# A change to a kernel

A Trainium2 kernel in raw Bass. Each change is traced through the code before it is run; then its result is given, and at the end why.

## The inputs

From the reference program:

~~~python
D_MODEL = 1024
BATCH = 1
SEQ = 1024
DEPTH = 2
GRID_W = 64
RET_HEADS = 4
RET_DK = 128
RET_DV = 128
RET_CHUNK = 128
NA_HEADS = 8
NA_DH = 64
NA_KH = 8
NA_KW = 16
GQA_HEADS = 8
GQA_KV_HEADS = 2
GQA_DH = 64
Q_BLOCK = 128
ROPE_THETA = 10000.0
RMS_EPS = 1e-6
LN_EPS = 1e-5
RET_W = RET_HEADS * RET_DV
NA_W = NA_HEADS * NA_DH
GQA_W = GQA_HEADS * GQA_DH
GQA_KV_W = GQA_KV_HEADS * GQA_DH
IN_SEGMENTS = (
    ("ret_q", RET_HEADS * RET_DK, False),
    ("ret_k", RET_HEADS * RET_DK, False),
    ("ret_v", RET_W, True),
    ("ret_z", RET_W, False),
    ("na_q", NA_W, False),
    ("na_k", NA_W, False),
    ("na_v", NA_W, True),
    ("na_z", NA_W, False),
    ("gqa_q", GQA_W, False),
    ("gqa_k", GQA_KV_W, False),
    ("gqa_v", GQA_KV_W, True),
    ("gqa_z", GQA_W, False),
    ("gate_a", D_MODEL, False),
    ("gate_b", D_MODEL, False),
    ("gate_c", D_MODEL, False),
)
D_IN = sum(s for _, s, _ in IN_SEGMENTS)
def setup_inputs(seed: int = 0) -> dict:
    key = jax.random.key(seed)
    ks = jax.random.split(key, 16)
    beta = (8.0 * DEPTH) ** -0.25
    x = jax.random.normal(ks[0], (BATCH, SEQ, D_MODEL), jnp.float32)
    seg_keys = jax.random.split(ks[1], len(IN_SEGMENTS))
    parts = [_dense(sk, (DEPTH, D_MODEL, size), D_MODEL, beta if is_v else 1.0)
             for sk, (_, size, is_v) in zip(seg_keys, IN_SEGMENTS)]
    w_in = jnp.concatenate(parts, axis=-1)
    eps = 2.0 ** (-5.0 - jnp.arange(RET_HEADS, dtype=jnp.float32))
    theta0 = jnp.log((1.0 - eps) / eps)
    ret_theta_fwd = theta0[None] + 0.1 * jax.random.normal(ks[2], (DEPTH, RET_HEADS), jnp.float32)
    ret_theta_bwd = theta0[None] + 0.1 * jax.random.normal(ks[3], (DEPTH, RET_HEADS), jnp.float32)
    ret_gn_gain = 1.0 + 0.02 * jax.random.normal(ks[4], (DEPTH, RET_W), jnp.float32)
    na_rpb = 0.02 * jax.random.normal(ks[5], (DEPTH, NA_HEADS, 2 * NA_KH - 1, 2 * NA_KW - 1), jnp.float32)
    gqa_q_norm = 1.0 + 0.02 * jax.random.normal(ks[6], (DEPTH, GQA_DH), jnp.float32)
    gqa_k_norm = 1.0 + 0.02 * jax.random.normal(ks[7], (DEPTH, GQA_DH), jnp.float32)
    w_branch_a = _dense(ks[8], (DEPTH, RET_W, D_MODEL), RET_W, beta)
    w_branch_b = _dense(ks[9], (DEPTH, NA_W, D_MODEL), NA_W, beta)
    w_branch_c = _dense(ks[10], (DEPTH, GQA_W, D_MODEL), GQA_W, beta)
    w_out = _dense(ks[11], (DEPTH, D_MODEL, D_MODEL), D_MODEL, beta)
    ln_gain = 1.0 + 0.02 * jax.random.normal(ks[12], (DEPTH, D_MODEL), jnp.float32)
    ln_bias = 0.02 * jax.random.normal(ks[13], (DEPTH, D_MODEL), jnp.float32)
    return {"x": x, "w_in": w_in, "ret_theta_fwd": ret_theta_fwd, "ret_theta_bwd": ret_theta_bwd,
            "ret_gn_gain": ret_gn_gain, "na_rpb": na_rpb, "gqa_q_norm": gqa_q_norm,
            "gqa_k_norm": gqa_k_norm, "w_branch_a": w_branch_a, "w_branch_b": w_branch_b,
            "w_branch_c": w_branch_c, "w_out": w_out, "ln_gain": ln_gain, "ln_bias": ln_bias}
def setup_inputs(seed=0):
    import zlib
    import numpy as np
    out = dict(_drawn_inputs(seed))
    spreads = {}
    factors = {'ret_theta_fwd': 22.408,
     'ret_gn_gain': 21.75,
     'na_rpb': 36.422,
     'gqa_q_norm': 8.0,
     'gqa_k_norm': 8.0,
     'w_branch_b': 8.0,
     'w_branch_c': 8.0}
    for name, (base, spread) in spreads.items():
        noise = np.random.default_rng([zlib.crc32(name.encode()), seed]).standard_normal(out[name].shape)
        drawn = base * np.exp(spread * noise) if base else spread * noise
        out[name] = __import__('jax').numpy.asarray(drawn.astype(out[name].dtype))
    for name, factor in factors.items():
        out[name] = (out[name] * factor).astype(out[name].dtype)
    return out
~~~

## The kernel

This version passes the check below. Parts that the changes do not touch are left out, as marked.

~~~python
import math
from contextlib import ExitStack
import concourse.bass as bass
from concourse import mybir
F32 = mybir.dt.float32
F32R = mybir.dt.float32r
BF16 = mybir.dt.bfloat16
ALU = mybir.AluOpType
ACT = mybir.ActivationFunctionType
AX = mybir.AxisListType
P = 128
BANK = 512
D_MODEL, SEQ, DEPTH = 1024, 1024, 2
NT = SEQ // P
NF = D_MODEL // P
GRID_W, NA_KH, NA_KW, NA_HEADS, DH = 64, 8, 16, 8, 64
RET_HEADS, DK, CHUNK = 4, 128, 128
KV_HEADS = 2
BR = 512
NB = BR // P
RPB_H, RPB_W = 2 * NA_KH - 1, 2 * NA_KW - 1
PAD_W = 2 * GRID_W - 1
REL_ROWS = 14
NEG = -1.0e30
ALPHA = (2.0 * DEPTH) ** 0.25
LN_EPS, RMS_EPS = 1e-5, 1e-6
RING = 4
COL, _at = {}, 0
for _name, _size in (("rq", 512), ("rk", 512), ("rv", 512), ("rz", 512), ("nq", 512), ("nk", 512), ("nv", 512),
                     ("nz", 512), ("cq", 512), ("ckv", 256), ("cz", 512), ("ga", 1024), ("gb", 1024), ("gc", 1024)):
    COL[_name] = _at
    _at += _size
BLOCKS = []
def _block(name, weight, col, ncol, kt, reader):
    BLOCKS.append((name, weight, col, ncol, kt, reader))
def _branch_end(m, z, gate, wb):
    _block(z, "w_in", COL[z], 512, NF, "act")
    for f in range(2):
        _block(f"{gate}{f}", "w_in", COL[gate] + f * BANK, BANK, NF, "act")
        _block(f"{wb}{f}", wb, f * BANK, BANK, NB, "dve")
for _n in ("nq", "nk", "nv"):
    _block(_n, "w_in", COL[_n], 512, NF, "act")
_branch_end(0, "nz", "gb", "w_b")
for _n in ("rq", "rk", "rv"):
    _block(_n, "w_in", COL[_n], 512, NF, "act")
_branch_end(1, "rz", "ga", "w_a")
_block("cq", "w_in", COL["cq"], 512, NF, "act")
_block("ckv", "w_in", COL["ckv"], 256, NF, "act")
_branch_end(2, "cz", "gc", "w_c")
for _f in range(2):
    _block(f"out{_f}", "w_out", _f * BANK, BANK, NF, "dve")
INDEX = {b[0]: i for i, b in enumerate(BLOCKS)}
CHUNKS = [(i, k) for i, b in enumerate(BLOCKS) for k in range(b[4])]
FIRST_CHUNK = [sum(b[4] for b in BLOCKS[:i]) for i in range(len(BLOCKS) + 1)]
def reads_before(block, reader):
    return 8 * sum(b[5] == reader for b in BLOCKS[:block])
BRANCH = (("nz", "gb", "w_b"), ("rz", "ga", "w_a"), ("cz", "gc", "w_c"))
TURN_X, TURN_O, TURN_Y = 0, (8, 16, 24), 32
TURNS = 40
def na_keys(qt):
    i = qt
    first = min(max(2 * i - NA_KH // 2, 0), SEQ // GRID_W - NA_KH)
    rows = NA_KH + (1 if 2 <= i <= NT - 3 else 0)
    return first * GRID_W, rows * GRID_W, first - 2 * i + NA_KH - 1 - 1
class Steps:
    def __init__(self, eng, sem):
        self.eng, self.sem, self.n = eng, sem, 0
    def done(self, ins):
        self.n += 1
        ins.then_inc(self.sem, 1)
    def wait(self):
        self.eng.wait_ge(self.sem, self.n)
def hybrid_encoder(nc, x, w_in, theta_f, theta_b, gn_gain, rpb, q_norm, k_norm, w_a, w_b, w_c, w_out,
                   ln_g, ln_b, c_ident, c_rope, c_axial, c_pos, c_edge, c_band, out):
    xcur = nc.dram_tensor("xcur", (SEQ, D_MODEL), F32, kind="Internal").ap()
    ysum = nc.dram_tensor("ysum", (SEQ, D_MODEL), F32, kind="Internal").ap()
    skew = nc.dram_tensor("skew", (DEPTH, NA_HEADS * RPB_H, GRID_W * PAD_W), F32, kind="Internal").ap()
# ... lines 78 to 83 left out
    with ExitStack() as ctx:
        def sb(name, shape, dt=F32):
            return ctx.enter_context(nc.sbuf_tensor(name, shape, dt))
        def sem(name):
            return ctx.enter_context(nc.semaphore(name))
# ... lines 89 to 94 left out
        work = sb("work", [P, 3 * NB * SEQ + 9472])
        ident = sb("ident", [P, P])
# ... lines 97 to 99 left out
        ps = ctx.enter_context(nc.psum_tensor("ps", [P, 8 * BANK], F32))
        def bank(u, n=1):
            return ps[:, u * BANK:(u + n) * BANK]
        LEN = NB * SEQ
        buf_a = work[:, 0:LEN].rearrange("p (c s) -> p c s", c=NB)
        buf_b = work[:, LEN:2 * LEN].rearrange("p (c s) -> p c s", c=NB)
        buf_c = work[:, 2 * LEN:3 * LEN].rearrange("p (c s) -> p c s", c=NB)
        REST = 3 * LEN
        def rest(a, n):
            return work[:, REST + a:REST + a + n]
        def rowtile(buf, t):
            return buf[:, :, t * P:(t + 1) * P]
        def heads64(buf, t):
            return rowtile(buf, t).rearrange("p c (g d) -> p c g d", d=DH)
        used = [0]
        def take(n):
            used[0] += n
            return small[:, used[0] - n:used[0]]
# ... lines 118 to 129 left out
        rstd = take(80)
        sumsq = take(80)
# ... lines 132 to 147 left out
        read_act = sem("read_act")
# ... lines 149 to 152 left out
        gated = sem("gated")
# ... lines 154 to 158 left out
        attn = []
# ... lines 160 to 182 left out
        ss_made = sem("ss_made")
        rms_made = sem("rms_made")
        kst_made = sem("kst_made")
        kt_full = sem("kt_full")
        kt_read = sem("kt_read")
# ... lines 188 to 195 left out
        dve_step = sem("dve_step")
# ... lines 197 to 222 left out
        g_p = [rest(0, 1024), rest(1024, 1024)]
        g_pt = [rest(2048, 1024), rest(3072, 1024)]
        q_stage = [rest(4096 + 1024 * s, 1024).rearrange("p (h w d) -> p h w d", h=8, w=2) for s in range(2)]
        k_stage = rest(6144, BANK)
        g_tmp = [rest(6656, 640), rest(7296, 640)]
        axial = rest(7936, 512).rearrange("p (t w d) -> p t w d", t=NT, w=2)
        qk_gain = rest(8448, 128)
        ckv = work[:, LEN:LEN + NT * 256].rearrange("p (t n) -> p t n", t=NT)
        k_stack = oT[:, 0]
# ... lines 232 to 235 left out
        def _(pe):
            def product(b):
                name, _, _, ncol, kt, _ = BLOCKS[b]
                by_channel = name in ("nq", "nk")
                for k in range(kt):
                    n = FIRST_CHUNK[b] + k
                    pe.wait_ge(w_ready, n + 1)
                    s = n % RING
                    for u in range(8):
                        if k == 0:
                            bank_free(b, u)
                        if by_channel:
                            c, half = u // 2, u % 2
                            tok = slice(half * BANK, (half + 1) * BANK)
                            cols = slice(c * P, (c + 1) * P)
                            dst = bank(u)
                            pe.matmul(dst, w_hi[:, s, cols], xT_hi[:, k, tok], start=k == 0, stop=False)
                            pe.matmul(dst, w_hi[:, s, cols], xT_lo[:, k, tok], start=False, stop=False)
                            mm = pe.matmul(dst, w_lo[:, s, cols], xT_hi[:, k, tok], start=False, stop=k == kt - 1)
                        else:
                            tok = slice(u * P, (u + 1) * P)
                            if name[:2] == "w_":
                                hi, lo = oT[:, 0, k, tok], oT[:, 1, k, tok]
                            else:
                                hi, lo = xT_hi[:, k, tok], xT_lo[:, k, tok]
                            dst = bank(u)[:, 0:ncol]
                            pe.matmul(dst, hi, w_hi[:, s, 0:ncol], start=k == 0, stop=False)
                            pe.matmul(dst, hi, w_lo[:, s, 0:ncol], start=False, stop=False)
                            mm = pe.matmul(dst, lo, w_hi[:, s, 0:ncol], start=False, stop=k == kt - 1)
                        if k == kt - 1:
                            mm.then_inc(bank_full, 1)
                    if k < kt - 1:
                        mm.then_inc(w_used, 1)
            def banks_read(b):
                if reads_before(b, "act"):
                    pe.wait_ge(read_act, reads_before(b, "act"))
                if reads_before(b, "dve"):
                    pe.wait_ge(read_dve, reads_before(b, "dve"))
            def bank_free(b, u):
                name = BLOCKS[b][0]
                if name in ("nz", "cz", "rz", "nq", "out0"):
                    return
                prev = BLOCKS[b - 1]
                which = read_act if prev[5] == "act" else read_dve
                pe.wait_ge(which, reads_before(b - 1, prev[5]) + u + 1)
            def turn(first, width, source_ready, source):
                for t in range(NT):
                    source_ready(t)
                    if t >= 4:
                        pe.wait_ge(turn_lo, first + t - 3)
                    dst = bank(2 * (t % 4), 2)
                    for f in range(width):
                        mm = pe.transpose(dst[:, f * P:(f + 1) * P], source(t, f), ident[:])
                    mm.then_inc(turn_full, 1)
            def branch_end(m):
                z, gate, wb = BRANCH[m]
                product(INDEX[z])
                banks_read(INDEX[z] + 1)
                turn(TURN_O[m], NB, lambda t: pe.wait_ge(gated, 8 * m + t + 1), lambda t, f: buf_a[:, f, t * P:(t + 1) * P])
                for f in range(2):
                    if f == 0:
                        pe.wait_ge(turn_lo, TURN_O[m] + NT)
                    product(INDEX[f"{gate}{f}"])
                    product(INDEX[f"{wb}{f}"])
            def attention(a, scores, n_keys, v_tile, before_pv):
                sig = attn[a]
                events = [0]
                turned_at = {}
                def s_step(i):
                    scores(i)
                def t_step(i):
                    pe.wait_ge(sig["p_ready"], i + 1)
                    if events[0]:
                        pe.wait_ge(sig["pt_act"], events[0])
                        pe.wait_ge(sig["pt_dve"], events[0])
                    probs = (na_p, g_p)[a][i % 2]
                    n = n_keys(i)
                    for j in range((n + P - 1) // P):
                        w = min(P, n - j * P)
                        mm = pe.transpose(bank(4, 2)[0:w, j * P:(j + 1) * P], probs[:, j * P:j * P + w], ident[:])
                    mm.then_inc(sig["pt_full"], 1)
                    events[0] += 1
                    turned_at[i] = events[0]
                def q_step(qt):
                    pe.wait_ge(sig["q_staged"], qt + 1)
                    if events[0]:
                        pe.wait_ge(sig["pt_act"], events[0])
                        pe.wait_ge(sig["pt_dve"], events[0])
                    for h in range(8):
                        mm = pe.transpose(bank(4, 2)[:, h * P:(h + 1) * P],
                                          q_stage[qt % 2][:, h].rearrange("p w d -> p (w d)"), ident[:])
                    mm.then_inc(sig["pt_full"], 1)
                    events[0] += 1
                    q_turned[qt] = events[0]
                def v_step(i):
                    qt, h = i // 8, i % 8
                    pe.wait_ge(sig["pt_act"], turned_at[i])
                    pe.wait_ge(sig["pt_dve"], turned_at[i])
                    if h == 0 and qt >= 2:
                        pe.wait_ge(sig["o_norm"], qt - 1)
                    turned = (na_pt, g_pt)[a][i % 2]
                    n = n_keys(i)
                    steps = (n + P - 1) // P
                    for j in range(steps):
                        w = min(P, n - j * P)
                        probs = na_pt_tail[0:w] if w < P else turned[:, j * P:(j + 1) * P]
                        mm = pe.matmul(bank(6 + qt % 2)[:, h * DH:(h + 1) * DH], probs, v_tile(i, j)[0:w],
                                       start=j == 0, stop=j == steps - 1)
                    mm.then_inc(sig["pv_done"], 1)
                if a == 1:
                    q_step(0)
                s_step(0)
                s_step(1)
                for i in range(64):
                    t_step(i)
                    if a == 1 and i % 8 == 4 and i // 8 + 1 < NT:
                        q_step(i // 8 + 1)
                    if i + 2 < 64:
                        s_step(i + 2)
                    if i >= 1:
                        v_step(i - 1)
                v_step(63)
# ... lines 358 to 388 left out
            def retention():
                for c in range(NT):
                    pe.wait_ge(v_weighted, c + 1)
                    if c == 0:
                        pe.wait_ge(qk_roped, 2 * NT)
                    if c >= 2:
                        pe.wait_ge(kvf_read, c - 1)
                        pe.wait_ge(kvb_read, c - 1)
                    dst = bank(2 * (c % 2), 2).rearrange("p (h w e) -> p h w e", h=RET_HEADS, w=2)
                    for h in range(RET_HEADS):
                        mm = pe.matmul(dst[:, h], buf_b[:, h, c * P:(c + 1) * P], v_w[c % 2][:, :, h], start=True, stop=True)
                    mm.then_inc(kv_full, 1)
                for c in range(NT):
                    if c == 0:
                        pe.wait_ge(kvf_read, NT)
                        pe.wait_ge(kvb_read, NT)
                    else:
                        pe.wait_ge(rt_read, 2 * c)
                    for h in range(RET_HEADS):
                        pe.transpose(bank(0)[:, h * P:(h + 1) * P], buf_b[:, h, c * P:(c + 1) * P], ident[:])
                    for h in range(RET_HEADS):
                        mm = pe.transpose(bank(1)[:, h * P:(h + 1) * P], buf_a[:, h, c * P:(c + 1) * P], ident[:])
                    mm.then_inc(rt_full, 1)
                    pe.wait_ge(rt_read, 2 * c + 2)
                    if c >= 1:
                        pe.wait_ge(rs_ready, c)
                    for h in range(RET_HEADS):
                        mm = pe.matmul(bank(2)[:, h * P:(h + 1) * P], kT_c[:, h], qT_c[:, h], start=True, stop=True)
                    mm.then_inc(rs_full, 1)
                    if c == 0:
                        pe.wait_ge(states_made, 1)
                    else:
                        pe.wait_ge(rx_read, c)
                    dst = bank(4, 2).rearrange("p (h w e) -> p h w e", h=RET_HEADS, w=2)
                    for h in range(RET_HEADS):
                        if c == 0:
                            pe.matmul(dst[:, h, 1], qT_c[:, h], st_all[:, 7, h], start=True, stop=True)
                        elif c == NT - 1:
                            pe.matmul(dst[:, h, 0], qT_c[:, h], st_all[:, c - 1, h], start=True, stop=True)
                        else:
                            pe.matmul(dst[:, h], qT_c[:, h], st_all[:, c - 1:c + 8:8, h], start=True, stop=True)
                    pe.wait_ge(rs_ready, c + 1)
                    if c >= 1:
                        pe.wait_ge(ro_copied, c)
                    for h in range(RET_HEADS):
                        mm = pe.matmul(bank(6)[:, h * P:(h + 1) * P], sT_c[:, h * P:(h + 1) * P],
                                       buf_c[:, h, c * P:(c + 1) * P], start=True, stop=True)
                    mm.then_inc(ro_full, 1)
            pe.wait_ge(prep_landed, 16)
            pe.wait_ge(consts_made, 4)
            with pe.Fori(0, DEPTH) as layer:
                turn(TURN_X, NF, lambda t: pe.wait_ge(x_landed[t], 16), lambda t, f: rest_x[:, t, f * P:(f + 1) * P])
                pe.wait_ge(turn_lo, NT)
                for name in ("nq", "nk", "nv"):
                    product(INDEX[name])
                banks_read(INDEX["nv"] + 1)
                attention(0, na_scores, lambda i: na_keys(i // 8)[1],
                          lambda i, j: buf_c[:, (i % 8) // 2, (na_keys(i // 8)[0] // P + j) * P + (i % 2) * DH:
                                             (na_keys(i // 8)[0] // P + j) * P + (i % 2) * DH + DH], None)
                pe.wait_ge(attn[0]["o_norm"], NT)
                branch_end(0)
                for name in ("rq", "rk", "rv"):
                    product(INDEX[name])
                banks_read(INDEX["rv"] + 1)
                retention()
                pe.wait_ge(rx_read, NT)
                branch_end(1)
                for name in ("cq", "ckv"):
                    product(INDEX[name])
                banks_read(INDEX["ckv"] + 1)
                for t in range(NT):
                    pe.wait_ge(kst_made, t + 1)
                    if t >= 1:
                        pe.wait_ge(kt_read, t)
                    for g in range(4):
                        mm = pe.transpose(bank(0)[:, g * P:(g + 1) * P], k_stage[:, g * P:(g + 1) * P], ident[:])
                    mm.then_inc(kt_full, 1)
                pe.wait_ge(kt_read, NT)
                attention(1, gqa_scores, lambda i: SEQ,
                          lambda i, j: ckv[:, j, P + ((i % 8) // 4) * DH:P + ((i % 8) // 4) * DH + DH], None)
                pe.wait_ge(attn[1]["o_norm"], NT)
                branch_end(2)
                banks_read(INDEX["out0"])
                turn(TURN_Y, NF, lambda t: pe.wait_ge(y_part, 40 + t + 1), lambda t, f: rest_x[:, t, f * P:(f + 1) * P])
                pe.wait_ge(turn_lo, TURNS)
                for f in range(2):
# ... lines 475 to 478 left out
        def _(act):
            step = Steps(act, act_step)
            def read_block(name, dst, func=ACT.Copy, scale=1.0):
                b = INDEX[name]
                ncol = BLOCKS[b][3]
                for u in range(8):
                    act.wait_ge(bank_full, 8 * b + u + 1)
                    act.activation(dst(u), bank(u)[:, 0:ncol], func, scale=scale).then_inc(read_act, 1)
            def rows(buf):
                return lambda u: rowtile(buf, u)
            def turn_reads(first, width, dst):
                for t in range(NT):
                    act.wait_ge(turn_full, first + t + 1)
                    for half in range(width // 4):
                        ins = act.activation(dst[:, 4 * half:4 * half + 4, t * P:(t + 1) * P],
                                             bank(2 * (t % 4) + half).rearrange("p (f s) -> p f s", f=4), ACT.Copy)
                    ins.then_inc(turn_hi, 1)
            def branch_end(m):
                z, gate, wb = BRANCH[m]
                read_block(z, rows(buf_b), ACT.Silu)
                turn_reads(TURN_O[m], NB, oT[:, 0])
                for f in range(2):
                    b = INDEX[f"{gate}{f}"]
                    for u in range(8):
                        act.wait_ge(bank_full, 8 * b + u + 1)
                        if f == 1:
                            act.wait_ge(y_part, 16 * m + u + 1)
                        act.activation(rowtile(buf_c, u), bank(u), ACT.Sigmoid).then_inc(read_act, 1)
            def attention(a, n_keys):
                sig = attn[a]
                events = [0]
                def exps(i):
                    act.wait_ge(sig["neg_max"], i + 1)
                    if a == 0:
                        src = na_p[i % 2][:, 0:n_keys(i)]
                    else:
                        src = bank(2 * (i % 2), 2)
                        if i >= 2:
                            act.wait_ge(sig["pt_full"], turned_at[i - 2])
                    act.activation((na_p, g_p)[a][i % 2][:, 0:n_keys(i)], src, ACT.Exp, bias=neg_max[:, i % 2:i % 2 + 1],
                                   accum_out=row_sum[:, i:i + 1]).then_inc(sig["p_ready"], 1)
                def q_read(qt):
                    events[0] += 1
                    act.wait_ge(sig["pt_full"], events[0])
                    act.activation(q_stack[qt % 2][:, 0:4], bank(4).rearrange("p (h q) -> p h q", h=4),
                                   ACT.Copy).then_inc(sig["pt_act"], 1)
                turned_at = {}
                if a == 1:
                    q_read(0)
                exps(0)
                exps(1)
                for i in range(64):
                    events[0] += 1
                    turned_at[i] = events[0]
                    act.wait_ge(sig["pt_full"], events[0])
                    if i >= 2:
                        act.wait_ge(sig["pv_done"], i - 1)
                    act.activation((na_pt, g_pt)[a][i % 2][:, 0:BANK], bank(4), ACT.Copy).then_inc(sig["pt_act"], 1)
                    if a == 1 and i % 8 == 4 and i // 8 + 1 < NT:
                        q_read(i // 8 + 1)
                    if i + 2 < 64:
                        exps(i + 2)
# ... lines 541 to 548 left out
            with act.Fori(0, DEPTH) as layer:
# ... lines 550 to 584 left out
                act.wait_ge(y_part, 32)
                read_block("cq", rows(buf_a))
                read_block("ckv", lambda u: ckv[:, u])
                for t in range(NT):
                    act.wait_ge(kt_full, t + 1)
                    act.activation(k_stack[:, :, t * P:(t + 1) * P], bank(0).rearrange("p (g s) -> p g s", g=4),
                                   ACT.Copy).then_inc(kt_read, 1)
                attention(1, lambda i: SEQ)
                branch_end(2)
# ... lines 594 to 597 left out
        def _(dve):
            step = Steps(dve, dve_step)
            def turn_reads(first, width, dst, hi):
                for t in range(NT):
                    dve.wait_ge(turn_hi, first + t + 1)
                    for half in range(width // 4):
                        cols = (slice(None), slice(4 * half, 4 * half + 4), slice(t * P, (t + 1) * P))
                        ins = dve.tensor_tensor(dst[cols], bank(2 * (t % 4) + half).rearrange("p (f s) -> p f s", f=4),
                                                hi[cols].bitcast(F32), ALU.subtract)
                    ins.then_inc(turn_lo, 1)
            def branch_end(m):
                z, gate, wb = BRANCH[m]
                zb = reads_before(INDEX[z], "act")
                for t in range(NT):
                    dve.wait_ge(read_act, zb + t + 1)
                    dve.tensor_tensor(rowtile(buf_a, t), rowtile(buf_a, t), rowtile(buf_b, t), ALU.mult).then_inc(gated, 1)
                turn_reads(TURN_O[m], NB, oT[:, 1], oT[:, 0])
                for f in range(2):
                    b = INDEX[f"{wb}{f}"]
                    gates = reads_before(INDEX[f"{gate}{f}"], "act")
                    for u in range(8):
                        dve.wait_ge(bank_full, 8 * b + u + 1)
                        dve.wait_ge(read_act, gates + u + 1)
                        y = rest_x[:, u, f * BANK:(f + 1) * BANK]
                        y4 = y.rearrange("p (c s) -> p c s", c=4)
                        g = dve.tensor_tensor(y4, bank(u).rearrange("p (c s) -> p c s", c=4), rowtile(buf_c, u), ALU.mult)
                        g.then_inc(read_dve, 1)
                        if m == 0:
                            dve.wait_ge(read_dve, reads_before(b, "dve") + u + 1)
                            dve.sem_inc(y_part, 1)
                        else:
                            dve.wait_ge(read_dve, reads_before(b, "dve") + u + 1)
                            dve.wait_ge(yprev_landed, 16 * (2 * (m - 1) + f + 1))
                            dve.tensor_tensor(y, y, yprev[:, u], ALU.add).then_inc(y_part, 1)
            yprev = work[:, LEN:2 * LEN].rearrange("p (t n) -> p t n", t=NT)
            def attention(a, row_max, n_keys, before):
                sig = attn[a]
                events = [0]
                def q_read(qt):
                    events[0] += 1
                    dve.wait_ge(sig["pt_full"], events[0])
                    dve.tensor_copy(q_stack[qt % 2][:, 4:8], bank(5).rearrange("p (h q) -> p h q", h=4))\
                       .then_inc(sig["pt_dve"], 1)
                def normalise(qt):
                    dve.wait_ge(sig["pv_done"], 8 * qt + 8)
                    step.done(dve.reciprocal(inv_sum, row_sum[:, 8 * qt:8 * qt + 8]))
                    step.wait()
                    dve.tensor_tensor(heads64(buf_a, qt), bank(6 + qt % 2).rearrange("p (c g d) -> p c g d", c=4, g=2),
                                      inv_sum.rearrange("p (c g) -> p c g", g=2).unsqueeze(3).to_broadcast([P, 4, 2, DH]),
                                      ALU.mult).then_inc(sig["o_norm"], 1)
                turned_at = {}
                if a == 1:
                    before(0)
                    q_read(0)
                    before(1)
                row_max(0, turned_at)
                row_max(1, turned_at)
                for i in range(64):
                    events[0] += 1
                    turned_at[i] = events[0]
                    dve.wait_ge(sig["pt_full"], events[0])
                    if a == 1:
                        if i >= 2:
                            dve.wait_ge(sig["pv_done"], i - 1)
                        dve.tensor_copy(g_pt[i % 2][:, BANK:2 * BANK], bank(5)).then_inc(sig["pt_dve"], 1)
                    elif n_keys(i) > BANK:
                        dve.wait_ge(sig["pv_done"], i)
                        dve.tensor_copy(na_pt_tail[0:64], bank(5)[0:64, 0:P]).then_inc(sig["pt_dve"], 1)
                    else:
                        dve.sem_inc(sig["pt_dve"], 1)
                    if a == 1 and i % 8 == 4 and i // 8 + 1 < NT:
                        q_read(i // 8 + 1)
                        if i // 8 + 2 < NT:
                            before(i // 8 + 2)
                    if i + 2 < 64:
                        row_max(i + 2, turned_at)
                    if i >= 1 and (i - 1) % 8 == 7:
                        normalise((i - 1) // 8)
                normalise(NT - 1)
            def na_max(i, turned_at):
                sig, (qt, h) = attn[0], (i // 8, i % 8)
                _, n, first = na_keys(qt)
                dve.wait_ge(sig["s_full"], i + 1)
                if i >= 2:
                    dve.wait_ge(sig["pt_full"], turned_at[i - 2])
                bias = bias_tab[:, h, first:first + n // GRID_W].rearrange("p j c -> p (j c)")
                step.done(dve.tensor_tensor_reduce(na_p[i % 2][:, 0:n], bank(2 * (i % 2), 2)[:, 0:n], bias, 1.0, -3.0e38,
                                                   ALU.add, ALU.max, neg_max_raw[:, i % 2:i % 2 + 1]))
                step.wait()
                dve.tensor_scalar(neg_max[:, i % 2:i % 2 + 1], neg_max_raw[:, i % 2:i % 2 + 1], -1.0, None, ALU.mult)\
                   .then_inc(sig["neg_max"], 1)
# ... lines 689 to 723 left out
            def retention():
# ... lines 725 to 787 left out
                var = moments.rearrange("p (k w) -> p k w", w=2)[:, :, 1]
                dve.tensor_scalar(rstd[:, 0:32], var, LN_EPS, None, ALU.add).then_inc(gn_var, 1)
                dve.wait_ge(gn_rstd, 1)
                dve.wait_ge(gain_landed, 16)
# ... lines 792 to 815 left out
                    step.done(ins)
                step.wait()
                dve.sem_inc(kvf_read, 1)
            def rms_rope(x4, n_heads, t, r, gain, post):
                m1 = g_tmp[0][:, 0:n_heads * DH].rearrange("p (h d) -> p h d", d=DH)
                m2 = g_tmp[1][:, 0:n_heads * DH].rearrange("p (h d) -> p h d", d=DH)
                c = n_heads // 2
                m1_4 = m1.rearrange("p (c g) d -> p c g d", g=2)
                step.done(dve.tensor_tensor(m1_4, x4, r.rearrange("p (c g) -> p c g", g=2).unsqueeze(3)
                                            .to_broadcast([P, c, 2, DH]), ALU.mult))
                step.wait()
                step.done(dve.tensor_tensor(m1, m1, gain.unsqueeze(1).to_broadcast([P, n_heads, DH]), ALU.mult))
                step.wait()
                sin = axial[:, t, 1].unsqueeze(1).to_broadcast([P, n_heads, 32])
                dve.tensor_tensor(m2[:, :, 0:32], m1[:, :, 32:64], sin, ALU.mult)
                step.done(dve.tensor_tensor(m2[:, :, 32:64], m1[:, :, 0:32], sin, ALU.mult))
                step.wait()
                m1w = m1.rearrange("p h (w d) -> p (h w) d", w=2)
                step.done(dve.tensor_tensor(m1w, m1w, axial[:, t, 0].unsqueeze(1).to_broadcast([P, 2 * n_heads, 32]),
                                            ALU.mult))
                step.wait()
                m2_4 = m2.rearrange("p (c g) d -> p c g d", g=2)
                dve.tensor_tensor(x4[:, :, :, 0:32], m1_4[:, :, :, 0:32], m2_4[:, :, :, 0:32], ALU.subtract)
                step.done(dve.tensor_tensor(x4[:, :, :, 32:64], m1_4[:, :, :, 32:64], m2_4[:, :, :, 32:64], ALU.add))
                step.wait()
            def k4(t):
                return ckv[:, t, 0:P].rearrange("p (c g d) -> p c g d", c=1, g=2)
            def gqa_prepare():
                dve.wait_ge(gqa_consts, 16 * 3)
                base = reads_before(INDEX["cq"], "act")
                for t in range(NT):
                    dve.wait_ge(read_act, base + t + 1)
                    sq = g_tmp[0][:, 0:512].rearrange("p (c g d) -> p c g d", c=4, g=2)
                    step.done(dve.tensor_tensor(sq, heads64(buf_a, t), heads64(buf_a, t), ALU.mult))
                    step.wait()
                    step.done(dve.tensor_reduce(sumsq[:, 8 * t:8 * t + 8], g_tmp[0][:, 0:512].rearrange("p (h d) -> p h d", d=DH),
                                                AX.X, ALU.add))
                    step.wait()
                base += 8
                for t in range(NT):
                    dve.wait_ge(read_act, base + t + 1)
                    sq = g_tmp[0][:, 0:128]
                    step.done(dve.tensor_tensor(sq, ckv[:, t, 0:P], ckv[:, t, 0:P], ALU.mult))
                    step.wait()
                    step.done(dve.tensor_reduce(sumsq[:, 64 + 2 * t:66 + 2 * t], sq.rearrange("p (h d) -> p h d", d=DH),
                                                AX.X, ALU.add))
                    step.wait()
                dve.tensor_scalar(sumsq[:, 0:80], sumsq[:, 0:80], 1.0 / DH, RMS_EPS, ALU.mult, ALU.add).then_inc(ss_made, 1)
                dve.wait_ge(rms_made, 1)
                for t in range(NT):
                    rms_rope(k4(t), 2, t, rstd[:, 64 + 2 * t:66 + 2 * t], qk_gain[:, DH:2 * DH], None)
                    if t >= 1:
                        dve.wait_ge(kt_full, t)
                    st = k_stage.rearrange("p (g w b d) -> p g w b d", g=2, w=2, b=2)
                    kk = ckv[:, t, 0:P].rearrange("p (g d) -> p g d", g=2)
                    for b in range(2):
                        ins = dve.tensor_copy(st[:, :, 0, b].bitcast(F32R), kk)
                    step.done(ins)
                    step.wait()
                    for b in range(2):
                        ins = dve.tensor_tensor(st[:, :, 1, b], kk, st[:, :, 0, b], ALU.subtract)
                    ins.then_inc(kst_made, 1)
                for t in range(NT):
                    rms_rope(heads64(buf_a, t), 8, t, rstd[:, 8 * t:8 * t + 8], qk_gain[:, 0:DH], None)
            def stage_q(qt):
                st = q_stage[qt % 2].rearrange("p (c g) w d -> p c g w d", g=2)
                q = heads64(buf_a, qt)
                for g in range(2):
                    ins = dve.tensor_scalar(st[:, :, g, 0].bitcast(F32R), q[:, :, g], DH ** -0.5, None, ALU.mult)
                step.done(ins)
                step.wait()
                for g in range(2):
                    ins = dve.scalar_tensor_tensor(out=st[:, :, g, 1], in0=q[:, :, g], scalar=DH ** -0.5, in1=st[:, :, g, 0],
                                                   op0=ALU.mult, op1=ALU.subtract)
                ins.then_inc(attn[1]["q_staged"], 1)
            def out_project():
                b = INDEX["out0"]
# ... lines 893 to 950 left out
        def _(pool):
            pad = work[0:NA_HEADS * RPB_H, 0:2 * PAD_W].rearrange("p (l w) -> p l w", l=2)
            pool.memset(pad, NEG).then_inc(pad_made, 1)
            pool.memset(half_neg, -0.5).then_inc(consts_made, 1)
            pool.memset(row_neg[:], NEG).then_inc(consts_made, 1)
            pool.memset(row_pick[:], 0.0).then_inc(pad_made, 1)
            pool.wait_ge(pad_made, 2)
            pool.memset(row_pick[:, 0, 0:64], 1.0).then_inc(consts_made, 1)
            pool.memset(row_pick[:, 1, 64:P], 1.0).then_inc(consts_made, 1)
            pool.wait_ge(consts_made, 4)
            step = Steps(pool, pool_step)
            def split(first, last):
                for n in range(first, last):
                    s, ncol = n % RING, BLOCKS[CHUNKS[n][0]][3]
                    pool.wait_ge(w_landed[s], 16 * (n // RING + 1))
                    if n >= RING:
                        wait_used(n - RING)
                    step.done(pool.tensor_scalar(w_hi[:, s, 0:ncol], w_raw[:, s, 0:ncol], 1.0, 1.0, ALU.mult, ALU.mult))
                    step.wait()
                    pool.tensor_tensor(w_lo[:, s, 0:ncol], w_raw[:, s, 0:ncol], w_hi[:, s, 0:ncol].bitcast(F32), ALU.subtract)\
                        .then_inc(w_ready, 1)
            def wait_used(n):
                b, k = CHUNKS[n]
                if k == BLOCKS[b][4] - 1:
                    pool.wait_ge(bank_full, 8 * b + 8)
                else:
                    pool.wait_ge(w_used, n - b + 1)
            def power(dst, src):
                return pool.tensor_tensor(dst, src, half_neg.to_broadcast(list(src.shape)), ALU.pow)
            with pool.Fori(0, DEPTH) as layer:
                step.n = 0
                split(0, FIRST_CHUNK[INDEX["rz"]] + 4)
                pool.wait_ge(gn_var, 1)
                power(rstd[:, 0:32], rstd[:, 0:32]).then_inc(gn_rstd, 1)
                split(FIRST_CHUNK[INDEX["rz"]] + 4, FIRST_CHUNK[INDEX["cz"]])
                pool.wait_ge(ss_made, 1)
                power(rstd[:, 0:80], sumsq[:, 0:80]).then_inc(rms_made, 1)
                split(FIRST_CHUNK[INDEX["cz"]], len(CHUNKS))
                for t in range(NT):
                    pool.wait_ge(ln_var, t + 1)
                    power(rstd[:, t:t + 1], rstd[:, t:t + 1]).then_inc(ln_rstd, 1)
                    if t >= 1:
                        pool.wait_ge(ln_scaled, t)
                        pool.tensor_tensor(x_res[:, t - 1], x_res[:, t - 1], ln_rows[:, 1], ALU.add).then_inc(ln_done, 1)
                pool.wait_ge(ln_scaled, NT)
                pool.tensor_tensor(x_res[:, NT - 1], x_res[:, NT - 1], ln_rows[:, 1], ALU.add).then_inc(ln_done, 1)
                pool.sem_inc(layer_end, 1)
                pool.wait_ge(layer_go, layer + 1)
        @block.sync
        def _(sp):
            sp.dma_start(xcur, x[0]).then_inc(xcur_copied, 16)
            sp.dma_start(ident[:], c_ident).then_inc(prep_landed, 16)
            pad = work[0:NA_HEADS * RPB_H, 0:2 * PAD_W].rearrange("p (l w) -> p l w", l=2)
            sp.wait_ge(pad_made, 1)
# ... lines 1005 to 1025 left out
                def at(name):
                    return FIRST_CHUNK[INDEX[name]]
# ... lines 1028 to 1049 left out
                def spill(m, f):
                    sp.wait_ge(y_part, 16 * m + 8 * f + 8)
                    sp.dma_start(ysum_tiles[:, :, f * BANK:(f + 1) * BANK], rest_x[:, :, f * BANK:(f + 1) * BANK])\
                      .then_inc(y_spilled, 16)
# ... lines 1054 to 1098 left out
_INS = ["x", "w_in", "ret_theta_fwd", "ret_theta_bwd", "ret_gn_gain", "na_rpb", "gqa_q_norm", "gqa_k_norm",
# ... lines 1100 to 1110 left out
    def tiles(a):
        both = np.stack([np.cos(a), np.sin(a)], 1).astype(f)
        return np.ascontiguousarray(both.reshape(NT, P, -1).transpose(1, 0, 2).reshape(P, -1))
# ... lines 1114 to 1124 left out
def kernel(**inputs):
# ... lines 1126 to 1132 left out
    for name, a in given.items():
        arrays[f"in_{name}"] = a
        args.append(nc.dram_tensor(f"in_{name}", a.shape, mybir.dt.from_np(a.dtype), kind="ExternalInput").ap())
    args.append(nc.dram_tensor("out_0", (1, SEQ, D_MODEL), F32, kind="ExternalOutput").ap())
# ... lines 1137 to 1140 left out
~~~

## The check

Each version is built for the chip and then run in the instruction-level simulator with its race detector on. The run must end, and the outputs must be finite and agree with the reference within bounds. A version can fail by a data race, a semaphore race, a deadlock, NaN or inf, wrong values, a read of memory that it has not written, or a refusal by the build. The simulator fills memory that was never written with NaN and refuses most reads of bytes that still belong to an earlier tile.

## Change 1, to the kernel above

~~~diff
--- before.py
+++ after.py
@@ -33,20 +33,19 @@
 BLOCKS = []
 def _block(name, weight, col, ncol, kt, reader):
     BLOCKS.append((name, weight, col, ncol, kt, reader))
-def _branch_end(m, z, gate, wb):
-    _block(z, "w_in", COL[z], 512, NF, "act")
+def _project(*names):
+    for n in names:
+        _block(n, "w_in", COL[n], 256 if n == "ckv" else 512, NF, "act")
+def _merge(gate, wb):
     for f in range(2):
         _block(f"{gate}{f}", "w_in", COL[gate] + f * BANK, BANK, NF, "act")
         _block(f"{wb}{f}", wb, f * BANK, BANK, NB, "dve")
-for _n in ("nq", "nk", "nv"):
-    _block(_n, "w_in", COL[_n], 512, NF, "act")
-_branch_end(0, "nz", "gb", "w_b")
-for _n in ("rq", "rk", "rv"):
-    _block(_n, "w_in", COL[_n], 512, NF, "act")
-_branch_end(1, "rz", "ga", "w_a")
-_block("cq", "w_in", COL["cq"], 512, NF, "act")
-_block("ckv", "w_in", COL["ckv"], 256, NF, "act")
-_branch_end(2, "cz", "gc", "w_c")
+_project("nq", "nk", "nv", "nz")
+_merge("gb", "w_b")
+_project("rq", "rk", "rv", "rz")
+_merge("ga", "w_a")
+_project("cq", "ckv", "cz")
+_merge("gc", "w_c")
 for _f in range(2):
     _block(f"out{_f}", "w_out", _f * BANK, BANK, NF, "dve")
 INDEX = {b[0]: i for i, b in enumerate(BLOCKS)}
@@ -223,7 +222,7 @@
         g_p = [rest(0, 1024), rest(1024, 1024)]
         g_pt = [rest(2048, 1024), rest(3072, 1024)]
         q_stage = [rest(4096 + 1024 * s, 1024).rearrange("p (h w d) -> p h w d", h=8, w=2) for s in range(2)]
-        k_stage = rest(6144, BANK)
+        k_stage = rest(0, NT * BANK).rearrange("p (t s) -> p t s", t=NT)
         g_tmp = [rest(6656, 640), rest(7296, 640)]
         axial = rest(7936, 512).rearrange("p (t w d) -> p t w d", t=NT, w=2)
         qk_gain = rest(8448, 128)
@@ -273,7 +272,7 @@
                     pe.wait_ge(read_dve, reads_before(b, "dve"))
             def bank_free(b, u):
                 name = BLOCKS[b][0]
-                if name in ("nz", "cz", "rz", "nq", "out0"):
+                if name in ("nq", "nz", "rz", "gc0", "out0"):
                     return
                 prev = BLOCKS[b - 1]
                 which = read_act if prev[5] == "act" else read_dve
@@ -289,8 +288,9 @@
                     mm.then_inc(turn_full, 1)
             def branch_end(m):
                 z, gate, wb = BRANCH[m]
-                product(INDEX[z])
-                banks_read(INDEX[z] + 1)
+                if m < 2:
+                    product(INDEX[z])
+                    banks_read(INDEX[z] + 1)
                 turn(TURN_O[m], NB, lambda t: pe.wait_ge(gated, 8 * m + t + 1), lambda t, f: buf_a[:, f, t * P:(t + 1) * P])
                 for f in range(2):
                     if f == 0:
@@ -453,15 +453,13 @@
                 retention()
                 pe.wait_ge(rx_read, NT)
                 branch_end(1)
-                for name in ("cq", "ckv"):
+                for name in ("cq", "ckv", "cz"):
                     product(INDEX[name])
-                banks_read(INDEX["ckv"] + 1)
+                banks_read(INDEX["cz"] + 1)
                 for t in range(NT):
                     pe.wait_ge(kst_made, t + 1)
-                    if t >= 1:
-                        pe.wait_ge(kt_read, t)
                     for g in range(4):
-                        mm = pe.transpose(bank(0)[:, g * P:(g + 1) * P], k_stage[:, g * P:(g + 1) * P], ident[:])
+                        mm = pe.transpose(bank(t)[:, g * P:(g + 1) * P], k_stage[:, t, g * P:(g + 1) * P], ident[:])
                     mm.then_inc(kt_full, 1)
                 pe.wait_ge(kt_read, NT)
                 attention(1, gqa_scores, lambda i: SEQ,
@@ -495,7 +493,8 @@
                     ins.then_inc(turn_hi, 1)
             def branch_end(m):
                 z, gate, wb = BRANCH[m]
-                read_block(z, rows(buf_b), ACT.Silu)
+                if m < 2:
+                    read_block(z, rows(buf_b), ACT.Silu)
                 turn_reads(TURN_O[m], NB, oT[:, 0])
                 for f in range(2):
                     b = INDEX[f"{gate}{f}"]
@@ -585,9 +584,10 @@
                 act.wait_ge(y_part, 32)
                 read_block("cq", rows(buf_a))
                 read_block("ckv", lambda u: ckv[:, u])
+                read_block("cz", rows(buf_c), ACT.Silu)
                 for t in range(NT):
                     act.wait_ge(kt_full, t + 1)
-                    act.activation(k_stack[:, :, t * P:(t + 1) * P], bank(0).rearrange("p (g s) -> p g s", g=4),
+                    act.activation(k_stack[:, :, t * P:(t + 1) * P], bank(t).rearrange("p (g s) -> p g s", g=4),
                                    ACT.Copy).then_inc(kt_read, 1)
                 attention(1, lambda i: SEQ)
                 branch_end(2)
@@ -608,9 +608,12 @@
             def branch_end(m):
                 z, gate, wb = BRANCH[m]
                 zb = reads_before(INDEX[z], "act")
+                if m == 2:
+                    dve.wait_ge(attn[1]["o_norm"], NT)
                 for t in range(NT):
                     dve.wait_ge(read_act, zb + t + 1)
-                    dve.tensor_tensor(rowtile(buf_a, t), rowtile(buf_a, t), rowtile(buf_b, t), ALU.mult).then_inc(gated, 1)
+                    dve.tensor_tensor(rowtile(buf_a, t), rowtile(buf_a, t), rowtile(buf_c if m == 2 else buf_b, t),
+                                      ALU.mult).then_inc(gated, 1)
                 turn_reads(TURN_O[m], NB, oT[:, 1], oT[:, 0])
                 for f in range(2):
                     b = INDEX[f"{wb}{f}"]
@@ -667,12 +670,17 @@
                         dve.sem_inc(sig["pt_dve"], 1)
                     if a == 1 and i % 8 == 4 and i // 8 + 1 < NT:
                         q_read(i // 8 + 1)
-                        if i // 8 + 2 < NT:
-                            before(i // 8 + 2)
                     if i + 2 < 64:
                         row_max(i + 2, turned_at)
                     if i >= 1 and (i - 1) % 8 == 7:
                         normalise((i - 1) // 8)
+                    if a == 1 and i >= 5:
+                        qt, part = (i + 3) // 8 + 1, (i + 3) % 8
+                        if qt < NT:
+                            if part < 5:
+                                q_parts(qt, part)
+                            elif part == 5:
+                                stage_q(qt)
                 normalise(NT - 1)
             def na_max(i, turned_at):
                 sig, (qt, h) = attn[0], (i // 8, i % 8)
@@ -816,28 +824,32 @@
                     step.done(ins)
                 step.wait()
                 dve.sem_inc(kvf_read, 1)
-            def rms_rope(x4, n_heads, t, r, gain, post):
+            def rms_rope(x4, n_heads, t, r, gain, part):
                 m1 = g_tmp[0][:, 0:n_heads * DH].rearrange("p (h d) -> p h d", d=DH)
                 m2 = g_tmp[1][:, 0:n_heads * DH].rearrange("p (h d) -> p h d", d=DH)
                 c = n_heads // 2
                 m1_4 = m1.rearrange("p (c g) d -> p c g d", g=2)
-                step.done(dve.tensor_tensor(m1_4, x4, r.rearrange("p (c g) -> p c g", g=2).unsqueeze(3)
-                                            .to_broadcast([P, c, 2, DH]), ALU.mult))
-                step.wait()
-                step.done(dve.tensor_tensor(m1, m1, gain.unsqueeze(1).to_broadcast([P, n_heads, DH]), ALU.mult))
-                step.wait()
+                m2_4 = m2.rearrange("p (c g) d -> p c g d", g=2)
+                m1w = m1.rearrange("p h (w d) -> p (h w) d", w=2)
                 sin = axial[:, t, 1].unsqueeze(1).to_broadcast([P, n_heads, 32])
-                dve.tensor_tensor(m2[:, :, 0:32], m1[:, :, 32:64], sin, ALU.mult)
-                step.done(dve.tensor_tensor(m2[:, :, 32:64], m1[:, :, 0:32], sin, ALU.mult))
-                step.wait()
-                m1w = m1.rearrange("p h (w d) -> p (h w) d", w=2)
-                step.done(dve.tensor_tensor(m1w, m1w, axial[:, t, 0].unsqueeze(1).to_broadcast([P, 2 * n_heads, 32]),
-                                            ALU.mult))
-                step.wait()
-                m2_4 = m2.rearrange("p (c g) d -> p c g d", g=2)
-                dve.tensor_tensor(x4[:, :, :, 0:32], m1_4[:, :, :, 0:32], m2_4[:, :, :, 0:32], ALU.subtract)
-                step.done(dve.tensor_tensor(x4[:, :, :, 32:64], m1_4[:, :, :, 32:64], m2_4[:, :, :, 32:64], ALU.add))
-                step.wait()
+                if part == 0:
+                    ins = dve.tensor_tensor(m1_4, x4, r.rearrange("p (c g) -> p c g", g=2).unsqueeze(3)
+                                            .to_broadcast([P, c, 2, DH]), ALU.mult)
+                elif part == 1:
+                    ins = dve.tensor_tensor(m1, m1, gain.unsqueeze(1).to_broadcast([P, n_heads, DH]), ALU.mult)
+                elif part == 2:
+                    dve.tensor_tensor(m2[:, :, 0:32], m1[:, :, 32:64], sin, ALU.mult)
+                    ins = dve.tensor_tensor(m2[:, :, 32:64], m1[:, :, 0:32], sin, ALU.mult)
+                elif part == 3:
+                    ins = dve.tensor_tensor(m1w, m1w, axial[:, t, 0].unsqueeze(1).to_broadcast([P, 2 * n_heads, 32]),
+                                            ALU.mult)
+                else:
+                    dve.tensor_tensor(x4[:, :, :, 0:32], m1_4[:, :, :, 0:32], m2_4[:, :, :, 0:32], ALU.subtract)
+                    ins = dve.tensor_tensor(x4[:, :, :, 32:64], m1_4[:, :, :, 32:64], m2_4[:, :, :, 32:64], ALU.add)
+                step.done(ins)
+                step.wait()
+            def q_parts(qt, part):
+                rms_rope(heads64(buf_a, qt), 8, qt, rstd[:, 8 * qt:8 * qt + 8], qk_gain[:, 0:DH], part)
             def k4(t):
                 return ckv[:, t, 0:P].rearrange("p (c g d) -> p c g d", c=1, g=2)
             def gqa_prepare():
@@ -851,6 +863,11 @@
                     step.done(dve.tensor_reduce(sumsq[:, 8 * t:8 * t + 8], g_tmp[0][:, 0:512].rearrange("p (h d) -> p h d", d=DH),
                                                 AX.X, ALU.add))
                     step.wait()
+                dve.tensor_scalar(sumsq[:, 0:64], sumsq[:, 0:64], 1.0 / DH, RMS_EPS, ALU.mult, ALU.add).then_inc(ss_made, 1)
+                dve.wait_ge(rms_made, 1)
+                for qt in range(2):
+                    for part in range(5):
+                        q_parts(qt, part)
                 base += 8
                 for t in range(NT):
                     dve.wait_ge(read_act, base + t + 1)
@@ -860,13 +877,12 @@
                     step.done(dve.tensor_reduce(sumsq[:, 64 + 2 * t:66 + 2 * t], sq.rearrange("p (h d) -> p h d", d=DH),
                                                 AX.X, ALU.add))
                     step.wait()
-                dve.tensor_scalar(sumsq[:, 0:80], sumsq[:, 0:80], 1.0 / DH, RMS_EPS, ALU.mult, ALU.add).then_inc(ss_made, 1)
-                dve.wait_ge(rms_made, 1)
+                dve.tensor_scalar(sumsq[:, 64:80], sumsq[:, 64:80], 1.0 / DH, RMS_EPS, ALU.mult, ALU.add).then_inc(ss_made, 1)
+                dve.wait_ge(rms_made, 2)
                 for t in range(NT):
-                    rms_rope(k4(t), 2, t, rstd[:, 64 + 2 * t:66 + 2 * t], qk_gain[:, DH:2 * DH], None)
-                    if t >= 1:
-                        dve.wait_ge(kt_full, t)
-                    st = k_stage.rearrange("p (g w b d) -> p g w b d", g=2, w=2, b=2)
+                    for part in range(5):
+                        rms_rope(k4(t), 2, t, rstd[:, 64 + 2 * t:66 + 2 * t], qk_gain[:, DH:2 * DH], part)
+                    st = k_stage[:, t].rearrange("p (g w b d) -> p g w b d", g=2, w=2, b=2)
                     kk = ckv[:, t, 0:P].rearrange("p (g d) -> p g d", g=2)
                     for b in range(2):
                         ins = dve.tensor_copy(st[:, :, 0, b].bitcast(F32R), kk)
@@ -875,8 +891,6 @@
                     for b in range(2):
                         ins = dve.tensor_tensor(st[:, :, 1, b], kk, st[:, :, 0, b], ALU.subtract)
                     ins.then_inc(kst_made, 1)
-                for t in range(NT):
-                    rms_rope(heads64(buf_a, t), 8, t, rstd[:, 8 * t:8 * t + 8], qk_gain[:, 0:DH], None)
             def stage_q(qt):
                 st = q_stage[qt % 2].rearrange("p (c g) w d -> p c g w d", g=2)
                 q = heads64(buf_a, qt)
@@ -982,10 +996,13 @@
                 split(0, FIRST_CHUNK[INDEX["rz"]] + 4)
                 pool.wait_ge(gn_var, 1)
                 power(rstd[:, 0:32], rstd[:, 0:32]).then_inc(gn_rstd, 1)
-                split(FIRST_CHUNK[INDEX["rz"]] + 4, FIRST_CHUNK[INDEX["cz"]])
+                split(FIRST_CHUNK[INDEX["rz"]] + 4, FIRST_CHUNK[INDEX["ckv"]] + 6)
                 pool.wait_ge(ss_made, 1)
-                power(rstd[:, 0:80], sumsq[:, 0:80]).then_inc(rms_made, 1)
-                split(FIRST_CHUNK[INDEX["cz"]], len(CHUNKS))
+                power(rstd[:, 0:64], sumsq[:, 0:64]).then_inc(rms_made, 1)
+                split(FIRST_CHUNK[INDEX["ckv"]] + 6, FIRST_CHUNK[INDEX["cz"]] + 4)
+                pool.wait_ge(ss_made, 2)
+                power(rstd[:, 64:80], sumsq[:, 64:80]).then_inc(rms_made, 1)
+                split(FIRST_CHUNK[INDEX["cz"]] + 4, len(CHUNKS))
                 for t in range(NT):
                     pool.wait_ge(ln_var, t + 1)
                     power(rstd[:, t:t + 1], rstd[:, t:t + 1]).then_inc(ln_rstd, 1)
~~~

### Trace

1. The diff, hunk by hunk.
 - Block table: `_project` and `_merge` replace `_branch_end`.
 - `k_stage`: 512 columns at rest 6144 become `[P, 8, 512]` at rest 0..4096.
 - `bank_free`: exempt list loses "cz", gains "gc0".
 - PE `branch_end`: z product only for m < 2. PE main: cz product before the k transposes, which now use `bank(t)` and lose their `kt_read` wait.
 - ACT: cz Silu goes to `buf_c` before the k copies; copies read `bank(t)`.
 - DVE `branch_end`: `o_norm` wait for m == 2, multiply by `buf_c`.
 - DVE `attention`: query rope in five parts, then `stage_q`, spread over trips.
 - `rms_rope` split by part; `gqa_prepare` in two statistics stages.
 - Pool: two powers, `ss_made` 1 and 2, `rms_made` 1 and 2.

2. Block order. The old table runs nq nk nv nz gb0 w_b0 gb1 w_b1, rq rk rv rz ..., cq ckv cz gc0 w_c0 gc1 w_c1, out0 out1. `_project` and `_merge` append the same order, ckv at 256 columns. `INDEX`, `FIRST_CHUNK` and all `reads_before` values are unchanged.

3. Are cz's banks free? `bank_free(cz, u)` waits for `read_act` at ckv's base + u + 1, so bank u has been read by `read_block("ckv", ...)`. ACT's order cq, ckv, cz matches the counts. `banks_read(INDEX["cz"] + 1)` then waits for all eight cz reads before k transposes touch any bank.

4. k transposes. Trip t writes `bank(t)[:, 0:512]`, one whole bank; trip 0 uses bank 0, trip 7 bank 7. With eight banks and eight staging rows nothing is reused, so the lost `kt_read` and `kt_full` waits guard nothing. ACT waits `kt_full` t+1 and reads `bank(t)` while PE is in later banks, so the PSUM collision rule is kept. `pe.wait_ge(kt_read, NT)` closes the banks before `q_step(0)` writes 4 and 5.

5. `k_stage` against its neighbours. Columns 0..4096 cover `g_p` and `g_pt`; `q_stage` starts at 4096 and `g_tmp` at 6656. Can `exps(0)` overwrite `k_stage` before PE reads it? ACT passes `kt_full` 8 in its k loop before attention, and PE increments it on each trip's last transpose; matmuls complete in issue order per the Trainium skill's TensorE page. The first `g_pt` writes come later still. For earlier occupants: `rest_x`'s placement is left out. If it lies here, its spill is one DMA per half over all tiles, so old rows at 6144 and `g_tmp` needed that same DMA finished. The printed gate is `dve.wait_ge(gqa_consts, 16 * 3)`; the SP side is hidden.

6. `buf_c` as the z buffer. Its last branch-1 reader is the multiply signalled through `read_dve`, waited before the add that raises `y_part`; ACT's `y_part` 32 wait precedes all three blocks. In branch 2, may the sigmoid overwrite the Silu values too early? ACT finishes `turn_reads(TURN_O[2], ...)` first. Its last `turn_full` needs PE to pass `gated` 24, raised by the multiplies that read `buf_c`. That chain orders all eight tiles.

7. gc0 without `bank_free`. The preceding bank users are the output transposes. `pe.wait_ge(turn_lo, TURN_O[m] + NT)` at f == 0 means DVE has subtracted all of them after ACT copied them. Before that turn PE waits `o_norm` 8, and the turn additionally waits `gated` 17 onward, so attention's banks are done.

8. `buf_a` between normalisation and gating. Formerly cz's reads came after `o_norm` through PE; now `read_act` is met before attention. The last `normalise(7)` and the first gating multiply are neighbours on DVE, where the Trainium skill's VectorE page says a read after write needs a semaphore. The added `dve.wait_ge(attn[1]["o_norm"], NT)` supplies it.

9. Spread query rope. i=5 gives (5+3)//8+1 = 2, part 0; i=9 part 4; i=10 `stage_q(2)`. PE calls `q_step(2)` at i=12. For qt=7, parts run at 45..49, staging at 50, PE at 52; i=53 gives qt 8, skipped. Tiles 0 and 1 are roped in `gqa_prepare`. A middle trip: qt=4 at i=21..25, staged at 26, used at 28. Could PE wait for staging while DVE waits for PE? At i=10 DVE needs `pt_full` for turn 10 and `pv_done` 9, both reachable before `q_step(2)`, and `row_max(12)` is issued before staging. No cycle arises.

10. Reuse in that loop. `stage_q(2)` overwrites slot 0, read by `q_step(0)`; DVE's `q_read(0)` waited its `pt_full`. `stage_q(3)` at i=18 follows `q_step(1)`, consumed by `q_read(1)` at i=4. `normalise(0)` at i=9 writes tile 0 while rope writes tile 2; `normalise(2)` at i=25 is after staging of tile 2. Each part ends in `step.wait()`, so `m1` and `m2` carry across trips safely, provided hidden `gqa_max` leaves `g_tmp` alone.

11. Statistics. DVE scales `sumsq[:, 0:64]` after a step wait, signals, and waits `rms_made` 1. Pool writes `rstd[:, 0:64]`. Later columns 64..80 take `ss_made` 2 and `rms_made` 2. Pool cannot make the second increment before DVE has passed the first wait. The key squares reuse `g_tmp[0]` only after rope's step wait. `rstd[:, 0:64]` now lives into attention; its next printed Pool writer is the layer norm power, behind `ln_var`.

12. Pool's stopping points. Is there a ring deadlock? Pool stops at ckv+6 for `ss_made` 1, which needs only cq's reads: all cq chunks are split. Splitting ckv+5 needs chunk ckv+1 used, available to PE. Stop two at cz+4 needs ckv's reads; splitting cz+3 needs ckv+7, hence `bank_full` of ckv. PE then waits in cz chunk 4 while DVE finishes ckv statistics, so both resume. The order in which SP issues loads and the `gqa_consts` copies is left out; the earlier stop at ckv+6 narrows that lead, and the printed lines show no cycle.

13. Longer-lived constants. `axial` and `qk_gain` are now read through i=49. Printed writers of that area are `rest_x` products in branch 2, which come after attention on DVE. SP's later loads are hidden. `yprev` goes to `buf_b`, holding `ckv`; the old z product in `buf_b` already had to be gated before that load, and `gated` still follows attention.

14. Weighing. No printed line yields a race, a cycle or a wrong value. The riskiest access is the gating multiply right after the last normalisation, closed by the new `o_norm` wait; next is `k_stage` under `g_p`, closed by ACT's eight `kt_full` waits. The residual doubt is SP's hidden load order and constant lifetimes. The forecast is a pass.

Verdict before the run: it passes the check (chance of passing: 82 in 100).

### Result

The version passed the check.

## Why change 1 passed

A near version failed with a data race:

~~~text
RaceCondition: Single-core race (core 0)
READ(work) without proper synchronization with prior op WRITE(work) which is DVE instruction #1029, but this READ is only synchronized with DVE instructions through #1028.
Prior Instruction I-11402 : DVE TensorTensor wait:S[dve_step]>=295 out=[dt.float32@work_set+896:[[21760, 128], [1024, 4], [1, 128]]] in=[dt.float32@ps_set+3584:[[4096, 128], [1, 512]], dt.float32@small_set+66:[[400, 128], [1, 8], [0, 64]]] op=AluOpType.mult  update:S[gqa_o_norm]++1
[cut]
~~~

From that version to this one:

~~~diff
--- before.py
+++ after.py
@@ -609,4 +609,6 @@
                 z, gate, wb = BRANCH[m]
                 zb = reads_before(INDEX[z], "act")
+                if m == 2:
+                    dve.wait_ge(attn[1]["o_norm"], NT)
                 for t in range(NT):
                     dve.wait_ge(read_act, zb + t + 1)
~~~

The weak place is the gating multiply of branch 2. It reads `buf_a` after `normalise(NT - 1)` writes tile 7, and both run on DVE.

In the earlier kernel PE waited `attn[1]["o_norm"]` for NT before `branch_end(2)`. Only then did it compute cz, which ACT read, so the DVE's `read_act` wait was met only after normalisation. The change moves cz ahead of attention, so that wait orders nothing here. The added `dve.wait_ge(attn[1]["o_norm"], NT)` restores the order.

The near version differs by that wait and its `if`. Its message names the write: `gqa_o_norm` increment, offset 896 = 7 × 128, row 4 × 1024, thus `rowtile(buf_a, 7)`. The reader's text is cut; likely it is the multiply at t = 7, because the instructions through #1028 count as synchronized and the earlier tiles lie among them.

The rule is the detector's, shown by the message, that same-engine order is not enough between a DVE write and a later DVE read of the same bytes. The Trainium skill's VectorE page agrees that a read after write needs a semaphore, but says one intervening DVE op removed the stale read. Seven multiplies precede t = 7, so harm on the chip is not shown.

The trace in hindsight. The forecast was right. Step 8 decided it, naming the line whose removal raced.

Step 8's pair is false: "The last `normalise(7)` and the first gating multiply". The first reads tile 0; the pair is tile 7, read by the eighth. Step 14 repeats it.

Step 10 is false: "`normalise(0)` at i=9" and "`normalise(2)` at i=25". `(i - 1) % 8 == 7` gives 8 and 24. Its conclusion survives, since tile 2 is staged at i=10.

Step 12's "needs only cq's reads" is false: `dve.wait_ge(gqa_consts, 16 * 3)` comes first.

Step 13's "read through i=49" is false: for tile 7 `qk_gain` is last read in part 1 at i=46 and `axial` in part 3 at i=48, while part 4 at i=49 reads only `m1` and `m2`. Its conclusion is unaffected.

Steps 5 and 13 lean on left-out placement of `rest_x`, 10 on `gqa_max`, 12 on the load order. The pass settles those doubts for the simulator.

To carry over. When a change moves a producer ahead of a long phase, check whether its consumer's wait had also ordered another write through that producer, including a write on the consumer's own engine, and give that write its own wait.
